# A change to a kernel

A Trainium2 kernel in raw Bass. Each change is traced through the code before it is run; then its result is given, and at the end why.

## The inputs

From the reference program:

~~~python
D_MODEL = 1024
BATCH = 1
SEQ = 512
DEPTH = 1
DEC_BATCH = 8
DEC_SEQ = 1
PAST_LEN = 2048
PAGE_SIZE = 128
HEAD_DIM = 64
N_HEADS = 8
N_KV_HEADS = 2
GROUP = N_HEADS // N_KV_HEADS
ATTN_WIDTH = N_HEADS * HEAD_DIM
KV_WIDTH = N_KV_HEADS * HEAD_DIM
POOL_WIDTH = D_MODEL - ATTN_WIDTH
POOL_WINDOWS = (2, 4, 8, 16)
POOL_GROUP = POOL_WIDTH // len(POOL_WINDOWS)
POOL_BUF = max(POOL_WINDOWS) - 1
IN_WIDTH = ATTN_WIDTH + 2 * KV_WIDTH + POOL_WIDTH
WINDOW = 128
ATTN_BLOCK = 128
N_BUCKETS = 32
MAX_EXACT = 16
REL_MAX_DIST = 128
N_EXPERTS = 32
TOP_K = 4
D_FF = D_MODEL
SWIGLU_LIMIT = 7.0
SWIGLU_ALPHA = 1.702
MOE_BLOCK = 128
EPS = 1e-6
NEG_INF = -1e30
kernel_name = "hybrid_swa_pool_moe_adaln_step"
_drawn_inputs = setup_inputs
def setup_inputs(seed: int = 0) -> dict:
    key = jax.random.key(seed)
    ks = jax.random.split(key, 26)
    def nrm(k, shape, scale):
        return jax.random.normal(k, shape, jnp.float32) * scale
    W_BUF = min(WINDOW, PAST_LEN)
    D = D_MODEL
    return {
        'x_prompt': nrm(ks[0], (BATCH, SEQ, D), 1.0),
        'x_sample': nrm(ks[1], (DEC_BATCH, DEC_SEQ, D), 1.0),
        'cache_k': nrm(ks[2], (DEPTH, DEC_BATCH, W_BUF, N_KV_HEADS, HEAD_DIM), 1.0),
        'cache_v': nrm(ks[3], (DEPTH, DEC_BATCH, W_BUF, N_KV_HEADS, HEAD_DIM), 1.0),
        'state_pool': nrm(ks[4], (DEPTH, DEC_BATCH, POOL_BUF, POOL_WIDTH), 1.0),
        'c_prompt': nrm(ks[5], (BATCH, D), 1.0),
        'c_sample': nrm(ks[6], (DEC_BATCH, D), 1.0),
        'rel_bias': nrm(ks[7], (N_BUCKETS, N_HEADS), 0.5),
        'norm_mix': 1.0 + nrm(ks[8], (DEPTH, D), 0.1),
        'w_ada': nrm(ks[9], (DEPTH, D, 6 * D), D ** -0.5),
        'b_ada': nrm(ks[10], (DEPTH, 6 * D), 0.02),
        'w_in': nrm(ks[11], (DEPTH, D, IN_WIDTH), D ** -0.5),
        'q_norm': 1.0 + nrm(ks[12], (DEPTH, HEAD_DIM), 0.1),
        'k_norm': 1.0 + nrm(ks[13], (DEPTH, HEAD_DIM), 0.1),
        'sinks': nrm(ks[14], (DEPTH, N_HEADS), 1.0),
        'w_pool': nrm(ks[15], (DEPTH, len(POOL_WINDOWS), POOL_GROUP, POOL_GROUP), POOL_GROUP ** -0.5),
        'pool_scale': 0.5 + nrm(ks[16], (DEPTH, POOL_WIDTH), 0.1),
        'w_out': nrm(ks[17], (DEPTH, D, D), D ** -0.5),
        'norm_ffn': 1.0 + nrm(ks[18], (DEPTH, D), 0.1),
        'w_router': nrm(ks[19], (DEPTH, D, N_EXPERTS), D ** -0.5),
        'b_router': nrm(ks[20], (DEPTH, N_EXPERTS), 0.01),
        'w1': nrm(ks[21], (DEPTH, N_EXPERTS, D, 2 * D_FF), D ** -0.5),
        'b1': nrm(ks[22], (DEPTH, N_EXPERTS, 2 * D_FF), 0.01),
        'w2': nrm(ks[23], (DEPTH, N_EXPERTS, D_FF, D), D_FF ** -0.5),
        'b2': nrm(ks[24], (DEPTH, N_EXPERTS, D), 0.01),
    }
def setup_inputs(seed=0):
    import zlib
    import numpy as np
    out = dict(_drawn_inputs(seed))
    spreads = {}
    factors = {'b1': 8.0, 'b2': 8.0}
    for name, (base, spread) in spreads.items():
        noise = np.random.default_rng([zlib.crc32(name.encode()), seed]).standard_normal(out[name].shape)
        drawn = base * np.exp(spread * noise) if base else spread * noise
        out[name] = __import__('jax').numpy.asarray(drawn.astype(out[name].dtype))
    for name, factor in factors.items():
        out[name] = (out[name] * factor).astype(out[name].dtype)
    return out
~~~

## The kernel

This version passes the check below. Parts that the changes do not touch are left out, as marked.

~~~python
from contextlib import ExitStack
import numpy as np
import concourse.bass as bass
from concourse import mybir
from concourse.alu_op_type import AluOpType as ALU
ACT = mybir.ActivationFunctionType
AX_X = mybir.AxisListType.X
F32, F32R, BF16, I32, U32 = (mybir.dt.float32, mybir.dt.float32r, mybir.dt.bfloat16, mybir.dt.int32,
                             mybir.dt.uint32)
P = 128
D = 1024
SEQ, NS = 512, 8
TOK = SEQ + NS
HD, NH, NKV, GROUP = 64, 8, 2, 4
# ... lines 15 to 20 left out
TP = SEQ // P
TT = TP + 1
ROWS = [P] * TP + [NS]
TURN = [0, 1, 2, TP, 3]
KC = D // P
LINE = 3 * P - 1
# ... lines 27 to 42 left out
N_ROWS = 3 * NE + 352
# ... lines 44 to 68 left out
for after, unit in zip(FREED, LOADS[RING:]):
# ... lines 70 to 87 left out
    total, at = [0] * RING, {}
    for unit in LOADS:
        total[SLOT[unit]] += 16 * unit_dmas(*unit)
        at[unit] = total[SLOT[unit]]
# ... lines 92 to 103 left out
def build(nc, i, o):
    m = Record()
    m.i, m.o = i, o
    with ExitStack() as ctx:
# ... lines 108 to 114 left out
        def at(name, shape, dt, offset):
            return nc.alloc_sbuf_tensor_at(name, shape, dt, offset=offset)
# ... lines 117 to 121 left out
        m.bank = [ctx.enter_context(nc.psum_tensor(f"bank{b}", [P, 512], F32)) for b in range(8)]
        m.ident = small("ident", [P, P])
# ... lines 124 to 128 left out
        m.vecsT = small("vecsT", [P, 12])
        m.modT = small("modT", [P, 16, 9])
        m.g1T = small("g1T", [P, KC, 9])
# ... lines 132 to 139 left out
        m.den = small("den", [P, NH])
        m.rden = small("rden", [P, NH])
        m.sinks_bc = small("sinks_bc", [P, NH])
# ... lines 143 to 150 left out
        m.bias64 = small("bias64", [64, P + 1])
# ... lines 152 to 164 left out
        m.w_in = at("w_in_sb", [P, KC, IN_W], F32, wproj0)
        m.w_out = at("w_out_sb", [P, KC, D], F32, wproj0)
        m.Kc = at("Kc", [P, NS, P], F32, raw0 + 6 * SLOT_B)
        m.relrep = at("relrep", [NE + 1, NH], F32, raw0 + 6 * SLOT_B)
        m.Vc = at("Vc", [P, NS, P], F32, raw0 + 6 * SLOT_B + 4096)
        H0 = raw0 + UNITS * SLOT_B
# ... lines 171 to 176 left out
        m.line = at("line", [NH, LINE], F32, raw0 + 4 * SLOT_B)
        m.late_rows = at("late_rows", [9, 4 * D], F32, raw0 + 4 * SLOT_B)
        m.crow = at("crow", [9, D], F32, raw0 + 4 * SLOT_B + 12288)
        m.ada_more = [at(f"ada_more{n}", [P, 2048], F32, H0 + place) for n, place in enumerate((81216, 89600, 41216))]
        m.bada_01 = at("bada_01", [9, 2 * D], F32, H0 + 68928)
        m.xs = at("xs", [P, TT, D], F32, H0)
        m.hT = at("hT", [P, KC, TOK], F32, H0 + 20480)
# ... lines 184 to 188 left out
        m.U = at("U", [P, 4, BUF + SEQ], F32, H0 + 52160)
        m.Us = at("Us", [P, 4, NS], F32, H0 + 60608)
        m.xn = at("xn", [P, 2, D], F32, H0 + 60736)
        m.bias = at("bias", [P, NH, 2 * P], F32, H0 + 60736)
        m.gm_s = at("gm_s", [NS, D], F32, H0 + 60736)
        m.g2_s = at("g2_s", [NS, D], F32, H0 + 64832)
        m.bb = at("bb", [NE, 3 * D], F32, H0 + 68928)
        m.bb_lo = at("bb_lo", [NE, 3 * D], F32R, H0 + 68928)
        m.Pb = (at("Pb_even", [P, NH, 2 * P], F32, H0 + 68928),
                at("Pb_odd", [P, NH, 2 * P], F32, raw0 + (UNITS - 1) * SLOT_B))
        m.zs = at("zs", [NS, 768], F32, H0 + 68928)
        m.KcT = at("KcT", [P, NS, P], F32, H0 + 78144)
        m.h2 = at("h2", [P, 2, D], F32, H0 + 68928)
        m.PT = at("PT", [P, 2, 512], F32, H0 + 77120)
        m.sT = at("sT", [P, 64], F32, H0 + 77120)
        m.P64 = at("P64", [64, P], F32, H0 + 77376)
        m.PTs = at("PTs", [P, 64], F32, H0 + 77888)
        m.attn = at("attn", [P, NH * HD], F32, H0 + 81216)
# ... lines 207 to 209 left out
        m.la = at("la", [P, BUF + SEQ], F32, H0 + 83264)
        m.lb = at("lb", [P, BUF + SEQ], F32, H0 + 85376)
        m.dT = at("dT", [P, SEQ], F32, H0 + 87488)
# ... lines 213 to 218 left out
        m.mrow = at("mrow", [9, 2, 512], F32, H0 + 101888)
        m.ulast = at("ulast", [BUF, PW], F32, H0 + 101888)
        m.uslast = at("uslast", [NS, PW], F32, H0 + 81216)
        m.w_router = at("w_router_sb", [P, KC, NE], F32, H0 + 87488)
        m.oh_s = at("oh_s_sb", [NE + 1, P + 1], F32, H0 + 105984)
        m.relb = at("relb", [NE + 1, NH], F32, H0 + 106528)
        m.rel64 = at("rel64", [NE + 1, NS, NH], F32, H0 + 106560)
# ... lines 226 to 261 left out
        m.rows = et("rows_sb", [P, N_ROWS])
# ... lines 263 to 322 left out
def head(nc, m):
    i, o, bank, sem = m.i, m.o, m.bank, m.sem
# ... lines 325 to 331 left out
    s.mt_tr = signal("mt_tr")
    s.modT_ready = signal("modT_ready")
    s.us_rows = signal("us_rows")
    s.zs_ready = signal("zs_ready")
# ... lines 336 to 343 left out
    win_in = [signal(f"win_in{n}") for n in range(4)]
# ... lines 345 to 351 left out
    s.vecs_ready = signal("vecs_ready")
# ... lines 353 to 360 left out
    s.xT_act = signal("xT_act")
    s.xT_dve = signal("xT_dve")
    s.ada_used = signal("ada_used")
    s.h_ready = signal("h_ready")
    s.rel_ready = signal("rel_ready")
    s.line_tr = signal("line_tr")
    s.line_ready = signal("line_ready")
    s.skew_out = signal("skew_out")
    s.bias_in = signal("bias_in")
    s.bias64_tr = signal("bias64_tr")
    s.bias64_ready = signal("bias64_ready")
    s.bb_hi_done = signal("bb_hi_done")
    s.bb_lo_done = signal("bb_lo_done")
    s.bb_out = signal("bb_out")
    s.z_ready = signal("z_ready")
    s.sq_ready = signal("sq_ready")
    s.vt_ready = signal("vt_ready")
# ... lines 378 to 381 left out
    s.qk_ready = signal("qk_ready")
# ... lines 383 to 387 left out
    s.Us_ready = signal("Us_ready")
# ... lines 389 to 424 left out
    s.mr_ready = signal("mr_ready")
# ... lines 426 to 459 left out
    ADA = 24
    CHUNKS = ADA // 2
    WHOLE = 8
    BB_ALL = 10 * 16
# ... lines 464 to 466 left out
    def ada_unit(n):
        a = ada_place(n)
# ... lines 469 to 475 stand in the diff
        if (p, u) in EARLY:
            raw, landed = m.early[p, u][:], m.early_in
        else:
            raw, landed = m.raw[:, SLOT[p, u], :], m.raw_in[SLOT[p, u]]
        if (p, u) == LAST_UNIT:
            f = 2 * (u - W1_UNITS)
            rows = w2[ds(e), f * P:(f + 2) * P, :].rearrange("e (p k) n -> p (e k) n", k=2)
            sp.dma_start(raw[:, 0:D], rows[:, 0, :]).then_inc(landed, 16)
            sp.dma_start(raw[:, D:2 * D], rows[:, 1, :]).then_inc(m.early_in, 16)
# ... lines 485 to 499 left out
    with nc.Block() as block:
        @block.sync
        def _(sp):
            sp.dma_start(m.crow[0:NS, :], i["c_sample"]).then_inc(s.c_in, 16)
            sp.dma_start(m.crow[NS:NS + 1, :], i["c_prompt"]).then_inc(s.c_in, 16)
            def load_x(t):
# ... lines 506 to 512 stand in the diff
                src = i["w_ada"][0, half * 512:(half + 1) * 512, c * 512:(c + 1) * 512]
                sp.dma_start(ada_unit(n).rearrange("p (k n) -> p k n", k=4),
                             src.rearrange("(k p) n -> p k n", p=P)).then_inc(ada_in[ada_place(n)], 16)
# ... lines 516 to 531 stand in the diff
                    sp.wait_ge(s.skew_out, 16)
                    sp.dma_start(m.late_rows[:], i["b_ada"][0:1, 2 * D:6 * D].to_broadcast([9, 4 * D])
                                 ).then_inc(s.bada_in, 16)
                if n in (12, 14, 16, 18):
                    if n == 12:
                        sp.wait_ge(s.z_ready, TT)
# ... lines 538 to 544 left out
            sp.wait_ge(s.bb_out, BB_ALL)
            sp.wait_ge(s.mod_out, 3 * 16)
            def load_bc(k, dst):
                sp.dma_start(dst[:], m.modd[k, NS:NS + 1, :].to_broadcast([P, D])).then_inc(s.bc_in, 16)
            sp.wait_ge(s.ada_used, ADA)
# ... lines 550 to 560 left out
            sp.wait_ge(s.bias64_tr, 1)
# ... lines 562 to 567 left out
            def store_rows(t):
                n = TURN.index(t)
                sp.wait_ge(s.h2_ready, n + 1)
                sp.dma_start(m.h2d[tok(t), :], m.h2[0:ROWS[t], n % 2, :]).then_inc(h2_free[n % 2], 16)
                sp.dma_start(y_rows(o, t), m.xs[0:ROWS[t], t, :]).then_inc(m.x1_out, 16)
# ... lines 573 to 587 left out
        def _(gp):
            gp.memset(m.ident[:], 0.0).then_inc(s.pad_ready, 1)
# ... lines 590 to 594 left out
            for dst, src in ((m.relb[0:NE, :], i["rel_bias"]),
# ... lines 596 to 600 left out
                gp.dma_start(dst, src).then_inc(s.small_in, 16)
# ... lines 602 to 611 left out
            for n in range(4):
                gp.wait_ge(win_in[n], 16)
            gp.wait_ge(s.mr_ready, WHOLE // 2)
            gp.dma_start(m.bb[:, 0:2 * D], i["b1"][0]).then_inc(s.bb_in, 16)
            gp.dma_start(m.bb[:, 2 * D:3 * D], i["b2"][0]).then_inc(s.bb_in, 16)
            for dst, src in ((m.sinks_bc[:], i["sinks"].to_broadcast([P, NH])),
# ... lines 618 to 622 left out
                gp.dma_start(dst, src).then_inc(s.small_in, 16)
            gp.dma_start(m.yd[tok(TP), :], m.zero[0:NS, :]).then_inc(s.zero_out, 16)
# ... lines 625 to 627 left out
            gp.wait_ge(s.line_ready, 1)
            gp.dma_start(m.skew.rearrange("h (p n) -> h p n", n=LINE),
                         m.line[:].unsqueeze(1).to_broadcast([NH, P, LINE])).then_inc(s.skew_out, 16)
# ... lines 631 to 638 left out
            rows = m.bd.rearrange("e (s l) c -> e s l c", l=2)
            gp.dma_start(rows[:, :, 0, :], m.bb_hi[:].rearrange("e (s c) -> e s c", c=512)).then_inc(s.bb_out, 16)
            gp.dma_start(rows[:, :, 1, :], m.bb_lo[:].rearrange("e (s c) -> e s c", c=512)).then_inc(s.bb_out, 16)
            for l, part in enumerate((m.bb_hi, m.bb_lo)):
                up, down = part[:, 0:2 * D], part[:, 2 * D:3 * D].rearrange("e (q c) -> e q c", c=256)
                of = m.bd_32.rearrange("e (a q l) c -> e a l q c", a=2, l=2)[:, :, l]
                for sec in range(2):
                    cols = slice(256 * sec, 256 * sec + 256)
                    gp.dma_start(of[:, 0, :, cols], up[:, D * sec:D * sec + D].rearrange("e (q c) -> e q c", c=256)
                                 ).then_inc(s.bb_out, 16)
                    gp.dma_start(of[:, 1, :, cols], down).then_inc(s.bb_out, 16)
            gp.wait_ge(s.bb_out, BB_ALL)
            gp.dma_start(m.nf[:], i["norm_ffn"].to_broadcast([9, D])).then_inc(s.nf_in, 16)
            gp.wait_ge(s.kv_in, 32)
            gp.wait_ge(s.qk_ready, TT)
            gp.wait_ge(s.vt_ready, TT)
# ... lines 655 to 660 left out
            gp.wait_ge(s.us_rows, 2)
            gp.dma_start(su[:, BUF - 1], m.uslast[:]).then_inc(s.new_out, 16)
# ... lines 663 to 665 left out
            for g, w in enumerate(WINDOWS):
# ... lines 667 to 669 left out
                while step < w:
                    dst = (m.la, m.lb)[k % 2]
# ... lines 672 to 716 left out
            gp.dma_start(m.rows[:], i["rows"].to_broadcast([P, N_ROWS])).then_inc(s.rows_in, 16)
# ... lines 718 to 721 left out
            for v, dst in ((0, m.gm_s), (2, m.g2_s), (1, m.s2_s)):
                gp.dma_start(dst[:], m.modd[v, 0:NS, :]).then_inc(s.bcs_in, 16)
# ... lines 724 to 729 left out
            for n, t in enumerate(TURN[:3]):
                R = ROWS[t]
# ... lines 732 to 744 left out
            gp.wait_ge(s.bb_out, BB_ALL)
        @block.scalar
        def _(act):
# ... lines 748 to 752 left out
            def norm_x(t):
                R = ROWS[t]
# ... lines 755 to 768 left out
            def take_x(t):
                act.wait_ge(s.x_tr, 2 * t + 1)
                R = ROWS[t]
                nc.scalar.copy(m.hT[:, 0:4, tok(t)],
                               bank[0][:].rearrange("p (k n) -> p k n", k=4)[:, :, 0:R]).then_inc(s.xT_act, 1)
# ... lines 774 to 778 left out
            act.wait_ge(s.ada_used, WHOLE)
            act.wait_ge(s.mr_ready, WHOLE // 2)
            act.wait_ge(s.bb_in, 32)
            nc.scalar.copy(m.bb_hi[:], m.bb[:]).then_inc(s.bb_hi_done, 1)
            def take_qT(t):
                act.wait_ge(s.qk_tr, t + 1)
                if not t:
                    act.wait_ge(s.zero_out, 16)
                nc.scalar.copy(m.qT[:, :, tok(t)],
                               bank[0][:].rearrange("p (k n) -> p k n", k=4)[:, :, 0:ROWS[t]]).then_inc(s.qT_ready, 1)
            def take_sample_rows():
# ... lines 790 to 805 stand in the diff
                nc.scalar.activation(m.sq[0:R, 512:640], zk[0:R, 0:KVW], ACT.Square).then_inc(s.sq_ready, 1)
                nc.scalar.copy(m.vt[0:R, t, :], zk[0:R, KVW:2 * KVW]).then_inc(s.vt_ready, 1)
                act.wait_ge(s.hss_ready, t + 1)
                if t:
                    act.wait_ge(s.qk_ready, t)
# ... lines 811 to 815 left out
            for g in range(4):
# ... lines 817 to 819 left out
                nc.scalar.copy(m.U[:, g, BUF:], bank[4 + g][:]).then_inc(s.U_ready, 1)
            def exps(t, heads):
# ... lines 822 to 825 left out
                c0 = 0 if t else P
                for h in heads:
                    row = m.Pb[t % 2][:, h, c0:]
                    e = nc.scalar.activation(row, row, ACT.Exp, bias=m.negm[:, h:h + 1], accum_out=m.den[:, h:h + 1])
                    if h % 2:
                        e.then_inc(s.p_ready, 1)
                if heads[-1] == NH - 1:
                    nc.scalar.activation(m.esink[:], m.esink[:], ACT.Exp).then_inc(s.e_ready, 1)
            def take_PT(t, pairs):
                for j in pairs:
# ... lines 836 to 838 left out
                    if t:
                        nc.scalar.copy(m.PT[:, j % 2, :], bank[j % 2][:]).then_inc(s.pt_ev, 1)
                    else:
                        nc.scalar.copy(m.PT[:, j % 2, :].rearrange("p (a b n) -> p a b n", a=2, b=2)[:, :, 1, :],
                                       bank[j % 2][:].rearrange("p (a b n) -> p a b n", a=2, b=2)[:, :, 1, :]
                                       ).then_inc(s.pt_ev, 1)
            def take_attn(t):
                act.wait_ge(s.at_tr, t + 1)
                nc.scalar.copy(m.mixT[:, 0:4, tok(t)],
                               bank[3][:].rearrange("p (k n) -> p k n", k=4)).then_inc(s.at_ev, 1)
            exps(0, range(NH))
            for t in range(TP):
# ... lines 851 to 857 left out
                if t < TP - 1:
                    exps(t + 1, range(4 if t else 0, NH))
                act.wait_ge(s.pm_ready, t + 1)
                nc.scalar.activation(m.mixT[:, 4 + t, 0:SEQ], bank[4][:], ACT.Copy,
                                     scale=m.vecsT[:, 8 + t:9 + t]).then_inc(s.pm_done, 1)
            take_attn(TP - 1)
            act.wait_ge(s.pms_ready, 1)
            for g in range(4):
                nc.scalar.activation(m.mixT[:, 4 + g, SEQ:TOK], bank[2][:, g * NS:(g + 1) * NS], ACT.Copy,
                                     scale=m.vecsT[:, 8 + g:9 + g]).then_inc(s.pms_done, 1)
# ... lines 868 to 877 left out
            def take_h2T(t):
                n = TURN.index(t)
                for half in range(2):
# ... lines 881 to 883 left out
                    nc.scalar.copy(m.h2T[:, 4 * half:4 * half + 4, 0:ROWS[t]],
                                   bank[half][:].rearrange("p (k n) -> p k n", k=4)[:, :, 0:ROWS[t]]
                                   ).then_inc(s.h2T_ready, 1)
            def store_rows(t):
                n = TURN.index(t)
                act.wait_ge(s.h2_ready, n + 1)
                act.dma_start(m.h2d[tok(t), :], m.h2[0:ROWS[t], n % 2, :]).then_inc(h2_free[n % 2], 16)
                act.dma_start(y_rows(o, t), m.xs[0:ROWS[t], t, :]).then_inc(m.x1_last, 16)
            def gate_exps(t):
                R = ROWS[t]
# ... lines 894 to 930 left out
        def _(v):
            steps = [0]
            def step(ins):
                ins.then_inc(s.vector_step, 1)
                steps[0] += 1
                v.wait_ge(s.vector_step, steps[0])
            v.memset(m.eps[:], EPS).then_inc(s.eps_ready, 1)
            v.wait_ge(s.vecs_tr, 1)
# ... lines 939 to 951 stand in the diff
                    added = v.tensor_tensor(row, row, ada_bank[c][32 * q:32 * q + 9, :], ALU.add)
                if c in (8, 9):
                    step(added)
                    v.wait_ge(s.nf_in, 16)
                    added = v.scalar_tensor_tensor(row, row, 1.0, m.nf[:, c % 2 * 512:c % 2 * 512 + 512], ALU.add,
                                                   ALU.mult)
                added.then_inc(s.mr_ready, 1)
            for t in range(TT):
                R = ROWS[t]
                v.wait_ge(s.rms_ready, t + 1)
                v.reciprocal(m.rstd[0:R, t:t + 1], m.rstd[0:R, t:t + 1]).then_inc(s.rstd_ready, 1)
                if t:
                    v.wait_ge(s.x_tr, 2 * t)
                    v.tensor_copy(m.hT[:, 4:8, tok(t - 1)],
                                  bank[1][:].rearrange("p (k n) -> p k n", k=4)).then_inc(s.xT_dve, 1)
                if t in (2, TP):
                    mod_row(t // 2 - 1)
            v.wait_ge(s.x_tr, 2 * TT)
            v.tensor_copy(m.hT[:, 4:8, tok(TP)],
                          bank[1][:].rearrange("p (k n) -> p k n", k=4)[:, :, 0:NS]).then_inc(s.xT_dve, 1)
# ... lines 972 to 998 stand in the diff
                v.wait_ge(s.qk_tr, t + 1)
# ... lines 1000 to 1008 stand in the diff
                v.tensor_reduce(m.hss[0:R, :], m.sq[0:R, :].rearrange("p (h d) -> p h d", d=HD), AX_X,
                                ALU.add).then_inc(s.hss_ready, 1)
# ... lines 1011 to 1015 left out
                v.tensor_tensor(m.qn[0:R, :].rearrange("p (h d) -> p h d", d=HD),
                                zq[0:R, :].rearrange("p (h d) -> p h d", d=HD),
                                m.hrs[0:R, 0:NH].unsqueeze(2).to_broadcast([R, NH, HD]), ALU.mult)
                keys = m.kn[0:R, t // TP, :].rearrange("p (g d) -> p g d", d=HD)
                v.tensor_tensor(keys, zk[0:R, 0:KVW].rearrange("p (g d) -> p g d", d=HD),
                                m.hrs[0:R, NH:].unsqueeze(2).to_broadcast([R, NKV, HD]), ALU.mult).then_inc(s.kn_raw, 1)
                v.wait_ge(s.kn_raw, 2 * t + 1)
                v.tensor_tensor(m.qn[0:R, :].rearrange("p (h d) -> p h d", d=HD),
                                m.qn[0:R, :].rearrange("p (h d) -> p h d", d=HD),
                                m.qn_bc[0:R, :].unsqueeze(1).to_broadcast([R, NH, HD]), ALU.mult)
                v.tensor_tensor(keys, keys, m.kn_bc[0:R, :].unsqueeze(1).to_broadcast([R, NKV, HD]),
                                ALU.mult).then_inc(s.kn_raw, 1)
                v.wait_ge(s.kn_raw, 2 * t + 2)
                v.tensor_copy(m.kd[0:R, :, 0, :], keys)
                v.tensor_copy(m.kd[0:R, :, 1, :], keys).then_inc(s.qk_ready, 1)
                if t:
# ... lines 1032 to 1038 stand in the diff
            v.wait_ge(s.spT_ready, 1)
            for g, w in enumerate(WINDOWS):
                step(v.tensor_reduce(m.dTs[:, g, :], m.spT[:, g, :, BUF + 1 - w:], AX_X, ALU.add))
            v.wait_ge(s.Us_ready, 1)
            step(v.tensor_tensor(m.dTs[:], m.dTs[:], m.Us[:], ALU.add))
            for g, w in enumerate(WINDOWS):
                v.scalar_tensor_tensor(m.dTs[:, g, :], m.dTs[:, g, :], 1.0 / w, m.Us[:, g, :], ALU.mult,
                                       ALU.subtract).then_inc(s.dTs_ready, 1)
            def scores(t):
                c0 = 0 if t else P
                if not t:
                    v.wait_ge(s.bias_in, NH * 16)
                for j in range(4):
                    v.wait_ge(s.sc_ready, 4 * t + j + 1)
                    g, odd = j // 2, j % 2
                    heads = slice(4 * g + odd, 4 * g + odd + 3, 2)
                    if t >= 2:
                        v.wait_ge(s.pt_tr, 4 * (t - 2) + 2 * g + 2)
                    v.scalar_tensor_tensor(m.Pb[t % 2][:, heads, c0:],
                                           bank[4 + j][:].rearrange("p (a n) -> p a n", a=2)[:, :, c0:],
                                           HD ** -0.5, m.bias[:, heads, c0:], ALU.mult,
                                           ALU.add).then_inc(s.sc_used, 1)
            def maxima(t):
                c0 = 0 if t else P
                v.wait_ge(s.sc_used, 4 * t + 4)
                step(v.tensor_reduce(m.m8[:], m.Pb[t % 2][:, :, c0:], AX_X, ALU.max))
# ... lines 1065 to 1073 left out
            def normed(t):
# ... lines 1075 to 1081 left out
                v.tensor_tensor(m.attn[:].rearrange("p (h d) -> p h d", d=HD),
                                bank[3][:].rearrange("p (h d) -> p h d", d=HD),
                                m.rden[:].unsqueeze(2).to_broadcast([P, NH, HD]), ALU.mult).then_inc(s.attn_ready, 1)
            v.wait_ge(s.bb_out, BB_ALL)
# ... lines 1086 to 1089 left out
            for t in range(TP):
# ... lines 1091 to 1093 left out
                mod_row(2 * t + 4)
# ... lines 1095 to 1103 left out
            for g in range(NKV):
                for q in range(GROUP):
                    src = 64 * (q % 2)
                    v.tensor_copy(m.qsT[64 * g:64 * g + 64, g, :, q],
                                  m.qT[src:src + 64, 2 * g + q // 2, SEQ:TOK]).then_inc(s.qs_ready, 1)
            v.wait_ge(s.ur_tr, 1)
            v.tensor_copy(m.ulast[:], bank[0][0:BUF, :]).then_inc(s.ur_ready, 1)
            def sample_softmax():
                v.wait_ge(s.s_tr, 1)
                v.wait_ge(s.bias64_ready, 1)
# ... lines 1114 to 1116 left out
                v.tensor_tensor(m.s64[:, 0:1], m.s64[:, 0:1], m.bias64[:, P:P + 1], ALU.max).then_inc(s.s_step, 1)
                v.wait_ge(s.s_step, 1)
                v.tensor_scalar(m.s64[:, 1:2], m.s64[:, 0:1], -1.0, None, ALU.mult).then_inc(s.s_step, 1)
                v.tensor_tensor(m.s64[:, 3:4], m.bias64[:, P:P + 1], m.s64[:, 0:1], ALU.subtract).then_inc(s.s_step, 1)
# ... lines 1121 to 1157 left out
            def mixed(t):
# ... lines 1159 to 1167 left out
                for a in range(parts):
                    cs = slice(D // parts * a, D // parts * (a + 1))
# ... lines 1170 to 1207 left out
        def _(pe):
            mm, tr = nc.tensor.matmul, nc.tensor.transpose
            pe.wait_ge(s.ident_ready, 1)
            pe.wait_ge(s.vecs_in, 2 * 16)
            tr(bank[7][:, 0:12], m.vrow[:], m.ident[0:12, 0:12]).then_inc(s.vecs_tr, 1)
            pe.wait_ge(s.c_act, 1)
            for k in range(KC):
                last = tr(bank[6][:, 9 * k:9 * k + 9], m.crow[:, k * P:(k + 1) * P], m.ident[0:9, 0:9])
# ... lines 1216 to 1224 stand in the diff
                for k in range(4):
                    last = mm(ada_bank[c][32 * k:32 * k + 9, :], m.cT[:, 4 * half + k, :],
                              ada_unit(n)[:, k * 512:(k + 1) * 512], start=half == 0, stop=half == 1)
                last.then_inc(s.ada_used, 1)
            def turn_x(t):
                R = ROWS[t]
                pe.wait_ge(s.xn_ready, t + 1)
                for half in range(2):
                    if t:
                        pe.wait_ge((s.xT_act, s.xT_dve)[half], t)
                    for k in range(4):
                        c = 4 * half + k
# ... lines 1237 to 1260 stand in the diff
                R = ROWS[t]
                pe.wait_ge(s.qk_ready, t + 1)
                if t:
                    pe.wait_ge(s.qT_ready, t)
                    pe.wait_ge(s.kT_ready, t)
                else:
                    pe.wait_ge(s.xT_act, TT)
                    pe.wait_ge(s.xT_dve, TT)
                for c in range(4):
                    tr(bank[0][:, c * P:c * P + R], m.qn[0:R, c * P:(c + 1) * P], m.ident[0:R, 0:R])
                for g in range(NKV):
# ... lines 1272 to 1316 stand in the diff
                last.then_inc(s.u_ready, 1)
# ... lines 1318 to 1324 stand in the diff
            for g in range(4):
                last = tr(bank[0][:, g * 120:(g + 1) * 120], m.sp[:, g * P:(g + 1) * P], m.ident[0:120, 0:120])
            last.then_inc(s.sp_tr, 1)
            def score(t, banks=range(4)):
                c0 = 0 if t else P
                pe.wait_ge(s.qT_ready, t + 1)
                pe.wait_ge(s.kT_ready, t + 1)
                for g in range(2):
                    pair = [j for j in banks if j // 2 == g]
                    for j in pair:
# ... lines 1335 to 1340 left out
                        if j == 3 and t >= 2:
                            pe.wait_ge(s.mr_ready, 2 * t + 2)
                    for a in range(2):
                        for j in pair:
                            half = slice(64 * (j % 2), 64 * (j % 2) + 64)
                            last = mm(bank[4 + j][:, a * 256 + c0:a * 256 + 256], m.qT[half, 2 * g + a, tok(t)],
                                      m.kT[half, g, t * P - P + c0:t * P + P], start=True, stop=True)
                            if a:
                                last.then_inc(s.sc_ready, 1)
            def turn_P(t, j):
# ... lines 1351 to 1356 left out
                for a in range(2):
                    for kb in range(0 if t else 1, 2):
                        last = tr(bank[j % 2][:, (2 * a + kb) * P:(2 * a + kb + 1) * P],
                                  m.Pb[t % 2][:, 2 * j + a, kb * P:(kb + 1) * P], m.ident[:])
                last.then_inc(s.pt_tr, 1)
            def values(t, j):
                pe.wait_ge(s.pt_ev, 4 * t + j + 1)
                if not j:
                    if t:
                        pe.wait_ge(s.at_ev, t)
                    else:
                        pe.wait_ge(s.Us_ready, 1)
# ... lines 1369 to 1423 left out
            def sample_scores():
                pe.wait_ge(s.dTs_ready, 4)
                pe.wait_ge(s.mr_ready, CHUNKS)
# ... lines 1427 to 1430 left out
                pe.wait_ge(s.qs_ready, NH)
# ... lines 1432 to 1498 left out
            tr(bank[3][0:64, 0:P], m.sT[:], m.ident[:]).then_inc(s.s_tr, 1)
            mix_out(1, 5, KC)
            pe.wait_ge(s.s_norm, 1)
            tr(bank[3][:, 0:64], m.P64[:], m.ident[0:64, 0:64]).then_inc(s.s_ptr, 1)
# ... lines 1503 to 1533 left out
def experts(nc, m):
    bank, i, o = m.bank, m.i, m.o
# ... lines 1536 to 1560 left out
    def tok(t):
        return slice(t * P, t * P + ROWS[t])
# ... lines 1563 to 1574 left out
    def gate_up(c, h, at=(0, 1)):
# ... lines 1576 to 1603 left out
    def g_columns(c):
# ... lines 1605 to 1607 left out
        for q in range(max(n, 2)):
            rows = slice(0, P) if n == 1 else slice(q * P // n, (q + 1) * P // n)
# ... lines 1610 to 1621 left out
    with nc.Block() as block:
        @block.sync
        def _(sp):
# ... lines 1625 to 1654 left out
            sp.dma_start(m.yfs[:], quarters(m.yd[tok(TP), :])).then_inc(y_in, 16)
# ... lines 1656 to 1659 left out
        def _(gp):
            limit = {n: gp.to_reg(TOK * n - 1) for n in (1, 2, 4)}
            y_limit = {n: gp.to_reg(SEQ * n - 1) for n in (1, 2, 4)}
            def load_bias(e, buf, c):
                rows, table = (16, m.bd_32) if c == "D" else (12, m.bd)
# ... lines 1665 to 1751 left out
            def one(x):
# ... lines 1753 to 1773 left out
                for rows, cols, g in g_columns("B"):
                    gp.tensor_tensor(m.ostg[rows, cols], m.ost[rows, cols], g, ALU.mult).then_inc(wide_scaled, 1)
# ... lines 1776 to 1787 left out
        def _(act):
            def take_x(c, g, buf, before, split):
# ... lines 1790 to 1792 left out
                nc.scalar.copy(to[:, k:k + n, :].rearrange("p k n -> p (k n)"), bank[6][:, 0:n * P]).then_inc(x_ev, 1)
# ... lines 1794 to 1906 left out
        def _(v):
            steps = [0]
            def step(ins):
                ins.then_inc(rank_step, 1)
                steps[0] += 1
                v.wait_ge(rank_step, steps[0])
            def row(at, n):
                return m.rows[:, at:at + n]
            def one_hot(p):
# ... lines 1916 to 1924 left out
                if parts == 1:
                    v.tensor_tensor(m.oh[:, :, 0:n], at.unsqueeze(2).to_broadcast([P, TT, n]),
                                    slot.unsqueeze(1).to_broadcast([P, TT, n]), ALU.is_equal).then_inc(oh_ready, 1)
# ... lines 1928 to 2083 left out
            v.tensor_reduce(m.slot_gate[:, 0, 0:1], bank[6][:, 8:11].unsqueeze(1), AX_X, ALU.add).then_inc(gates_ready, 1)
# ... lines 2085 to 2161 left out
        def _(pe):
            tr = nc.tensor.transpose
            def mm(out, lhsT, rhs, start=False, stop=False):
                return nc.tensor.matmul(out, lhsT, rhs, start=start, stop=stop, skip_group_check=True)
# ... lines 2166 to 2422 left out
def constants():
    bucket = distance_bucket()
    line = np.zeros((NE + 1, 3 * P), np.float32)
# ... lines 2426 to 2434 left out
    rows = np.zeros((1, N_ROWS), np.float32)
# ... lines 2436 to 2450 left out
    for sec in range(3):
        for half in range(2):
            row = 4 * sec + 2 * half
            sel_row[row:row + 2, 2 * sec + half] = 1.0
            sel[row:row + 2, sec, 64 * half:64 * half + 64] = 1.0
    for q in range(4):
        for down in range(2):
            row = 8 * down + 2 * q
# ... lines 2459 to 2475 left out
~~~

## The check

Each version is built for the chip and then run in the instruction-level simulator with its race detector on. The run must end, and the outputs must be finite and agree with the reference within bounds. A version can fail by a data race, a semaphore race, a deadlock, NaN or inf, wrong values, a read of memory that it has not written, or a refusal by the build. The simulator fills memory that was never written with NaN and refuses most reads of bytes that still belong to an earlier tile.

## Change 1, to the kernel above

~~~diff
--- before.py
+++ after.py
@@ -469,7 +469,14 @@
         return m.raw[:, a, :] if a < ADA_SLOTS else m.ada_more[a - ADA_SLOTS][:]
     def ada_landed(n):
         return 16 * (1 + sum(ada_place(k) == ada_place(n) for k in range(n)))
-    ada_bank = [bank[2 + c % 2] if c < 4 else bank[2 + 5 * (c % 2)] for c in range(CHUNKS)]
+    FIRST = (0, 2, 1, 3)
+    ada_bank = [bank[(2, 1, 3, 1)[c]] if c < 4 else bank[2 + 5 * (c % 2)] for c in range(CHUNKS)]
+    def chunk_of(n):
+        return FIRST[n // 2] if n < WHOLE else n // 2
+    def z_q(t):
+        return bank[4 + t][:]
+    def z_kv(t):
+        return bank[2 + t // 2][:, 256 * (t % 2):256 * (t % 2) + 256]
     def tok(t):
         return slice(t * P, t * P + ROWS[t])
     def load_unit(sp, e, p, u):
@@ -506,7 +513,7 @@
                 src = i["x_prompt"][0, tok(t), :] if t < TP else i["x_sample"].rearrange("b t d -> (b t) d")
                 sp.dma_start(m.xs[0:ROWS[t], t, :], src).then_inc(x_in[t], 16)
             def load_ada(n):
-                c, half = n // 2, n % 2
+                c, half = chunk_of(n), n % 2
                 earlier = [k for k in range(n) if ada_place(k) == ada_place(n)]
                 if earlier:
                     sp.wait_ge(s.ada_used, earlier[-1] + 1)
@@ -516,16 +523,20 @@
             def store_mod(k):
                 sp.wait_ge(s.mr_ready, 2 * k + 6)
                 sp.dma_start(m.modd[k], m.late_rows[:, k * D:(k + 1) * D]).then_inc(s.mod_out, 16)
-            for t in range(TT):
-                load_ada(t)
-                load_x(t)
-            load_ada(TT)
-            for n in range(TT + 1, WHOLE):
-                load_ada(n)
-            for n in range(4):
+            def load_w_in(n):
                 sp.dma_start(m.w_in[:, 2 * n:2 * n + 2, :],
                              i["w_in"][0, 2 * n * P:(2 * n + 2) * P, :].rearrange("(k p) n -> p k n", p=P)
                              ).then_inc(win_in[n], 16)
+            for n, rows in enumerate(((0,), (1,), (2, 3), (TP,))):
+                for t in rows:
+                    load_x(t)
+                load_ada(n)
+            load_w_in(0)
+            load_w_in(1)
+            for n in range(4, WHOLE):
+                load_ada(n)
+            load_w_in(2)
+            load_w_in(3)
             for n in range(WHOLE, ADA):
                 load_ada(n)
                 if n == WHOLE + 2:
@@ -790,16 +801,16 @@
                 act.wait_ge(s.bb_out, BB_ALL)
                 for g, c0, c1, dst in ((0, 0, 320, m.zs[:, 0:320]), (1, 0, 320, m.zs[:, 320:640]),
                                        (2, 0, 128, m.zs[:, 640:768])):
-                    nc.scalar.copy(dst, bank[3][32 * g:32 * g + NS, c0:c1]).then_inc(s.zs_ready, 1)
-                nc.scalar.copy(m.uslast[:, 0:192], bank[3][64:64 + NS, 128:320]).then_inc(s.us_rows, 1)
-                nc.scalar.copy(m.uslast[:, 192:512], bank[3][96:96 + NS, 0:320]).then_inc(s.us_rows, 1)
+                    nc.scalar.copy(dst, bank[2][32 * g:32 * g + NS, c0:c1]).then_inc(s.zs_ready, 1)
+                nc.scalar.copy(m.uslast[:, 0:192], bank[2][64:64 + NS, 128:320]).then_inc(s.us_rows, 1)
+                nc.scalar.copy(m.uslast[:, 192:512], bank[2][96:96 + NS, 0:320]).then_inc(s.us_rows, 1)
                 act.wait_ge(s.zs_ready, 3)
             for t in range(TT):
-                R, zq, zk = ROWS[t], bank[4 + 2 * (t % 2)], bank[5 + 2 * (t % 2)]
+                R = ROWS[t]
                 act.wait_ge(s.z_ready, t + 1)
                 if t == TP:
                     take_sample_rows()
-                    zq, zk = m.zs[:, 0:512], m.zs[:, 512:768]
+                zq, zk = (z_q(t), z_kv(t)) if t < TP else (m.zs[:, 0:512], m.zs[:, 512:768])
                 if t:
                     act.wait_ge(s.hss_ready, t)
                 nc.scalar.activation(m.sq[0:R, 0:512], zq[0:R, :], ACT.Square).then_inc(s.sq_ready, 1)
@@ -939,13 +950,14 @@
             v.tensor_copy(m.vecsT[:], bank[7][:, 0:12]).then_inc(s.vecs_ready, 1)
             v.wait_ge(s.c_tr, 1)
             v.tensor_copy(m.cT[:].rearrange("p k n -> p (k n)"), bank[6][:, 0:72]).then_inc(s.cT_ready, 1)
-            def mod_row(c):
-                v.wait_ge(s.ada_used, 2 * c + 2)
+            def mod_row(n):
+                c = chunk_of(2 * n)
+                v.wait_ge(s.ada_used, 2 * n + 2)
                 v.wait_ge(s.bada_in, 16 if c < 4 else 32)
-                if c in (2, 3):
-                    v.wait_ge(s.mt_tr, c - 1)
+                if n in (2, 3):
+                    v.wait_ge(s.mt_tr, n - 1)
                 shift = m.bada_01[:, c * 512:c * 512 + 512] if c < 4 else m.late_rows[:, (c - 4) * 512:(c - 3) * 512]
-                row = m.mrow[:, c % 2, :] if c < 4 else shift
+                row = m.mrow[:, n % 2, :] if c < 4 else shift
                 added = v.tensor_tensor(row, ada_bank[c][0:9, :], shift, ALU.add)
                 for q in range(1, 4):
                     step(added)
@@ -972,27 +984,32 @@
             v.wait_ge(s.small_in, 7 * 16)
             v.wait_ge(s.pad_ready, 2)
             v.tensor_copy(m.relrep[:], m.relb[:]).then_inc(s.rel_ready, 1)
+            def modulate(half):
+                ks = slice(4 * half, 4 * half + 4)
+                v.wait_ge(s.mt_tr, 2 * half + 2)
+                v.tensor_copy(m.modT[:].rearrange("p (s h b) n -> p s h (b n)", s=2, h=2)[:, :, half, :],
+                              bank[(7, 0)[half]][:, 0:144].rearrange("p (s h n) -> p s h n", s=2, h=2)[:, :, half, :]
+                              ).then_inc(s.modT_ready, 1)
+                v.wait_ge(s.modT_ready, half + 1)
+                v.wait_ge(s.vecs_ready, 1)
+                step(v.scalar_tensor_tensor(m.g1T[:, ks, :], m.modT[:, 8 + 4 * half:12 + 4 * half, :], 1.0,
+                                            m.vecsT[:, ks].unsqueeze(2).to_broadcast([P, 4, 9]), ALU.add, ALU.mult))
+                v.wait_ge(s.xT_act, TT)
+                v.wait_ge(s.xT_dve, TT)
+                for k in range(4 * half, 4 * half + 4):
+                    v.tensor_scalar(m.hT[:, k, 0:SEQ], m.hT[:, k, 0:SEQ], m.g1T[:, k, 8:9], m.modT[:, k, 8:9],
+                                    ALU.mult, ALU.add).then_inc(s.h_ready, 1)
+            modulate(0)
+            v.wait_ge(s.line_tr, 1)
+            v.tensor_copy(m.line[:], bank[6][0:NH, 0:LINE]).then_inc(s.line_ready, 1)
+            v.wait_ge(s.bias64_tr, 1)
+            v.tensor_copy(m.bias64[:], bank[6][0:64, 0:P + 1]).then_inc(s.bias64_ready, 1)
             mod_row(2)
             mod_row(3)
-            v.wait_ge(s.mt_tr, 4)
-            v.tensor_copy(m.modT[:].rearrange("p c n -> p (c n)"), bank[7][:, 0:144]).then_inc(s.modT_ready, 1)
-            v.wait_ge(s.modT_ready, 1)
-            v.wait_ge(s.vecs_ready, 1)
-            step(v.scalar_tensor_tensor(m.g1T[:], m.modT[:, 8:16, :], 1.0,
-                                        m.vecsT[:, 0:8].unsqueeze(2).to_broadcast([P, 8, 9]), ALU.add, ALU.mult))
-            v.wait_ge(s.xT_act, TT)
-            v.wait_ge(s.xT_dve, TT)
-            for k in range(KC):
-                v.tensor_scalar(m.hT[:, k, 0:SEQ], m.hT[:, k, 0:SEQ], m.g1T[:, k, 8:9], m.modT[:, k, 8:9],
-                                ALU.mult, ALU.add).then_inc(s.h_ready, 1)
-                if k == 1:
-                    v.wait_ge(s.line_tr, 1)
-                    v.tensor_copy(m.line[:], bank[6][0:NH, 0:LINE]).then_inc(s.line_ready, 1)
+            modulate(1)
             step(v.tensor_tensor(m.hT[:, :, SEQ:TOK], m.hT[:, :, SEQ:TOK], m.g1T[:, :, 0:NS], ALU.mult))
             v.tensor_tensor(m.hT[:, :, SEQ:TOK], m.hT[:, :, SEQ:TOK], m.modT[:, 0:8, 0:NS],
                             ALU.add).then_inc(s.h_ready, 1)
-            v.wait_ge(s.bias64_tr, 1)
-            v.tensor_copy(m.bias64[:], bank[6][0:64, 0:P + 1]).then_inc(s.bias64_ready, 1)
             v.wait_ge(s.bb_hi_done, 1)
             v.tensor_tensor(m.bb_lo[:], m.bb[:], m.bb_hi[:].bitcast(F32), ALU.subtract).then_inc(s.bb_lo_done, 1)
             def take_kT(t):
@@ -1000,9 +1017,8 @@
                 v.tensor_copy(m.kT[:, :, tok(t)], bank[1][:, 0:2 * P].rearrange("p (k n) -> p k n", k=2)
                               [:, :, 0:ROWS[t]]).then_inc(s.kT_ready, 1)
             for t in range(TT):
-                R, zq, zk = ROWS[t], bank[4 + 2 * (t % 2)], bank[5 + 2 * (t % 2)]
-                if t == TP:
-                    zq, zk = m.zs[:, 0:512], m.zs[:, 512:768]
+                R = ROWS[t]
+                zq, zk = (z_q(t), z_kv(t)) if t < TP else (m.zs[:, 0:512], m.zs[:, 512:768])
                 v.wait_ge(s.sq_ready, 2 * t + 2)
                 if t:
                     v.wait_ge(s.hrs_ready, t)
@@ -1032,7 +1048,7 @@
                     take_kT(t - 1)
             take_kT(TP)
             v.wait_ge(s.us_tr, 1)
-            v.tensor_copy(m.Us[:].rearrange("p g n -> p (g n)"), bank[3][:, 0:4 * NS]).then_inc(s.Us_ready, 1)
+            v.tensor_copy(m.Us[:].rearrange("p g n -> p (g n)"), bank[2][:, 0:4 * NS]).then_inc(s.Us_ready, 1)
             v.wait_ge(s.sp_tr, 1)
             v.tensor_copy(m.spT[:].rearrange("p g b t -> p g (b t)"),
                           bank[0][:, 0:480].rearrange("p (g n) -> p g n", g=4)).then_inc(s.spT_ready, 1)
@@ -1216,9 +1232,13 @@
             last.then_inc(s.c_tr, 1)
             pe.wait_ge(s.cT_ready, 1)
             def ada(n):
-                c, half = n // 2, n % 2
+                c, half = chunk_of(n), n % 2
                 pe.wait_ge(ada_in[ada_place(n)], ada_landed(n))
-                if not half and c >= 2:
+                if n == 4:
+                    pe.wait_ge(s.xT_dve, TT)
+                if n == 6:
+                    pe.wait_ge(s.mr_ready, 3)
+                if not half and c >= 4:
                     pe.wait_ge(s.mr_ready, c - 1)
                 if not half and c >= 4 and c % 2:
                     pe.wait_ge(s.sc_used, 4 * min((c - 1) // 2, TP))
@@ -1237,24 +1257,21 @@
                         last = tr(bank[half][:, k * P:k * P + R], m.xn[0:R, t % 2, c * P:(c + 1) * P],
                                   m.ident[0:R, 0:R])
                     last.then_inc(s.x_tr, 1)
-            def turn_mod(c):
-                pe.wait_ge(s.mr_ready, c + 1)
+            def turn_mod(n):
+                c = chunk_of(2 * n)
+                pe.wait_ge(s.mr_ready, n + 1)
                 for b in range(4):
-                    last = tr(bank[7][:, (4 * c + b) * 9:(4 * c + b + 1) * 9], m.mrow[:, c % 2, b * P:(b + 1) * P],
-                              m.ident[0:9, 0:9])
+                    last = tr(bank[7 if n < 2 else 0][:, (4 * c + b) * 9:(4 * c + b + 1) * 9],
+                              m.mrow[:, n % 2, b * P:(b + 1) * P], m.ident[0:9, 0:9])
                 last.then_inc(s.mt_tr, 1)
             for t in range(TT):
-                ada(t)
-                if t == TP:
+                if t < TP:
+                    ada(t)
+                else:
                     pe.wait_ge(s.vecs_ready, 1)
                     turn_mod(0)
                 turn_x(t)
-            ada(TT)
-            turn_mod(1)
-            ada(6)
-            turn_mod(2)
-            ada(7)
-            turn_mod(3)
+            pe.wait_ge(s.rel_ready, 1)
             def bias_lines():
                 mm(bank[6][0:NH, 0:LINE], m.relrep[:], m.oh_line[:, 0:LINE], start=True, stop=True).then_inc(s.line_tr, 1)
             def turn_qk(t):
@@ -1272,45 +1289,49 @@
                     last = tr(bank[1][:, g * P:g * P + R], m.kd[0:R, g, :, :].rearrange("p a d -> p (a d)"),
                               m.ident[0:R, 0:R])
                 last.then_inc(s.qk_tr, 1)
-            pe.wait_ge(s.rel_ready, 1)
+            def project(t, half):
+                for k in range(4 * half, 4 * half + 4):
+                    if not t:
+                        if not k % 2:
+                            pe.wait_ge(win_in[k // 2], 16)
+                        pe.wait_ge(s.h_ready, k + 1)
+                    mm(z_q(t), m.hT[:, k, tok(t)], m.w_in[:, k, 0:512], start=(k == 0), stop=(k == KC - 1))
+                    last = mm(z_kv(t), m.hT[:, k, tok(t)], m.w_in[:, k, 512:768], start=(k == 0 and not t % 2),
+                              stop=(k == KC - 1), skip_group_check=True)
+                if half:
+                    last.then_inc(s.z_ready, 1)
+            bias_lines()
+            turn_mod(1)
             pe.wait_ge(s.modT_ready, 1)
-            for t in range(TT):
-                R, b = ROWS[t], 4 + 2 * (t % 2)
-                if t == 1:
-                    pe.wait_ge(s.line_ready, 1)
-                    mm(bank[6][0:64, 0:P + 1], m.rel64[:].rearrange("p b h -> p (b h)"), m.oh_s[:], start=True,
-                       stop=True).then_inc(s.bias64_tr, 1)
-                    pe.wait_ge(s.bias64_ready, 1)
-                if t == TP:
-                    pe.wait_ge(s.h_ready, KC + 1)
-                if t == TP:
-                    pe.wait_ge(s.mr_ready, 4)
-                    for k in range(KC):
-                        for g in range(4):
-                            last = mm(bank[3][32 * g:32 * g + R, 0:320], m.hT[:, k, tok(t)],
-                                      m.w_in[:, k, 320 * g:320 * g + 320], start=(k == 0), stop=(k == KC - 1))
-                    last.then_inc(s.z_ready, 1)
-                    turn_qk(t - 1)
-                    continue
-                if t >= 2:
-                    pe.wait_ge(s.qk_ready, t - 1)
-                    pe.wait_ge(s.vt_ready, t - 1)
-                for k in range(KC):
-                    if not t:
-                        if not k:
-                            bias_lines()
-                        pe.wait_ge(win_in[k // 2], 16)
-                        pe.wait_ge(s.h_ready, k + 1)
-                    mm(bank[b][0:R, :], m.hT[:, k, tok(t)], m.w_in[:, k, 0:512], start=(k == 0), stop=(k == KC - 1))
-                    last = mm(bank[b + 1][0:R, 0:256], m.hT[:, k, tok(t)], m.w_in[:, k, 512:768], start=(k == 0),
-                              stop=(k == KC - 1))
-                last.then_inc(s.z_ready, 1)
+            project(0, 0)
+            pe.wait_ge(s.line_ready, 1)
+            mm(bank[6][0:64, 0:P + 1], m.rel64[:].rearrange("p b h -> p (b h)"), m.oh_s[:], start=True,
+               stop=True).then_inc(s.bias64_tr, 1)
+            ada(4)
+            ada(5)
+            project(1, 0)
+            turn_mod(2)
+            ada(6)
+            ada(7)
+            pe.wait_ge(s.bias64_ready, 1)
+            project(2, 0)
+            turn_mod(3)
+            project(3, 0)
+            for t in range(TP):
+                project(t, 1)
                 if t:
                     turn_qk(t - 1)
+            pe.wait_ge(s.h_ready, KC + 1)
+            pe.wait_ge(s.vt_ready, 2)
+            pe.wait_ge(s.qk_ready, 2)
+            for k in range(KC):
+                for g in range(4):
+                    last = mm(bank[2][32 * g:32 * g + NS, 0:320], m.hT[:, k, tok(TP)],
+                              m.w_in[:, k, 320 * g:320 * g + 320], start=(k == 0), stop=(k == KC - 1))
+            last.then_inc(s.z_ready, 1)
+            turn_qk(TP - 1)
             for g in range(4):
-                if not g % 2:
-                    pe.wait_ge(s.vt_ready, 3 + g // 2)
-                    pe.wait_ge(s.qk_ready, 3 + g // 2)
+                pe.wait_ge(s.qk_ready, g + 1)
                 for k in range(KC):
                     last = mm(bank[4 + g][:], m.w_in[:, k, 768 + g * P:768 + (g + 1) * P], m.hT[:, k, 0:SEQ],
                               start=(k == 0), stop=(k == KC - 1))
@@ -1318,7 +1339,7 @@
             turn_qk(TP)
             pe.wait_ge(s.us_rows, 2)
             for g in range(4):
-                last = tr(bank[3][:, g * NS:(g + 1) * NS], m.uslast[:, g * P:(g + 1) * P], m.ident[0:NS, 0:NS])
+                last = tr(bank[2][:, g * NS:(g + 1) * NS], m.uslast[:, g * P:(g + 1) * P], m.ident[0:NS, 0:NS])
             last.then_inc(s.us_tr, 1)
             pe.wait_ge(s.qT_ready, TT)
             pe.wait_ge(s.small_in, 12 * 16)
~~~

### Trace

1. Hunks in order.
 - `FIRST`, `chunk_of`, `ada_bank`: chunks 0, 2, 1, 3 are computed in that order, in banks 2, 3, 1, 1. `z_q(t)` is bank 4+t. `z_kv(t)` is half of bank 2 (t=0,1) or bank 3 (t=2,3).
 - SP loads: x rows, ada 0..3, w_in 0..1, ada 4..7, w_in 2..3.
 - ACT: sample rows are read from bank 2, and `zq, zk` come from the new helpers.
 - DVE `mod_row(n)`: position n, chunk c, row `n % 2`.
 - DVE `modulate(half)`: reads bank 7 then bank 0, and writes `modT`, `g1T` and `hT`. The line and bias64 copies move.
 - DVE z loop and the Us copy from bank 2.
 - PE: waits in `ada`, banks in `turn_mod`, `project(t, half)`, the sample product and `us` transposes in bank 2.

2. Chunk indices. For n=0..7, `chunk_of` gives 0,0,2,2,1,1,3,3. `turn_mod(0)` writes bank 7 columns 0:36 and `turn_mod(1)` (c=2) writes 72:108. `turn_mod(2)` (c=1) writes bank 0 columns 36:72 and `turn_mod(3)` writes 108:144. With s=2, h=2, `modulate(0)` takes 0:36 and 72:108, and `modulate(1)` takes 36:72 and 108:144. All of those were written. `modT` chunks 0..3 and 8..11 go to half 0, which matches `m.modT[:, 8 + 4 * half:12 + 4 * half, :]` and `m.vecsT[:, ks]`. The values are right.

3. Is mrow overwritten too early? `mod_row(2)` waits `mt_tr` 1 and `mod_row(3)` waits `mt_tr` 2, so the row at `n % 2` has been transposed. Closed.

4. Does bank 1 still hold x transposes at `ada(4)`? `pe.wait_ge(s.xT_dve, TT)` covers its reader. `ada(6)` reuses bank 1 for c=3 and waits `mr_ready` 3, which follows `mod_row(2)`. Bank 0 at `turn_mod(2)`: PE has already passed `h_ready` 1 in `project(0, 0)`, and DVE issued those after `v.wait_ge(s.xT_act, TT)`. Closed.

5. Can the start-up deadlock?
 - DVE `mod_row(0)` needs `ada_used` 2 and `mod_row(1)` needs 4. PE runs `ada(0..3)` before `turn_mod(0)`.
 - PE then runs `bias_lines` and `turn_mod(1)` (`mr_ready` 2), giving `mt_tr` 2. DVE `modulate(0)` gives `modT_ready` 1 and `h_ready` 4.
 - PE `project(0, 0)` needs `win_in` 0,1 and `h_ready` up to 4. DVE gives `line_ready`, PE gives `bias64_tr`, DVE gives `bias64_ready`.
 - PE `ada(4)`, `ada(5)` make `ada_used` 6, so `mod_row(2)` gives `mr_ready` 3. `turn_mod(2)` and `ada(6)`, `ada(7)` follow. `mod_row(3)` gives 4, and `turn_mod(3)` gives `mt_tr` 4.
 - `modulate(1)` brings `h_ready` to 8, and the sample step brings it to 9 = KC+1.
 SP has w_in 0,1 ahead of ada 4, and w_in 2,3 are first needed in `project(0, 1)`. The body of `ada_place` is left out, but a wait on an earlier unit stays behind work already possible. No cycle appears.

6. Banks 6 and 7 as z_q. `project(2, 0)` writes bank 6 after `bias64_ready`. `project(3, 0)` writes bank 7 after `modT_ready` 1, the last read there. Both are ordered.

7. Accumulation in the shared kv banks. `project(0, 0)` starts bank 2 at k=0, and the Trainium skill's PSUM page says this clears bits over the whole 2 KiB bank in the written quadrants. `project(1, 0)` at k=0 has start False, finds columns 256:512 clear and overwrites. No later start lands in bank 2 until the sample product. Bank 3 behaves likewise with t=2, 3. `skip_group_check=True` stands on the kv products. The sums are right.

8. Are reads of the shared kv bank kept apart from PE writes? Second halves on PE:
 `for t in range(TP): project(t, 1)` then `if t: turn_qk(t - 1)`.
 For t=0, the last product increments `z_ready` to 1. There is no `turn_qk`, so `project(1, 1)` is issued next. Its inner waits are all under `if not t`, so it waits on nothing. It writes `z_kv(1)` = bank 2 columns 256:512 on 128 partitions, four times.
 ACT meanwhile passes `act.wait_ge(s.z_ready, t + 1)` with value 1. It squares bank 4, then runs `nc.scalar.activation(m.sq[0:R, 512:640], zk[0:R, 0:KVW], ACT.Square)` with zk = bank 2 columns 0:256, and then the `vt` copy from the same bank.
 Nothing orders these two ACT reads against the four bank 2 writes of `project(1, 1)`.

9. Do the disjoint columns save it? The skill's PSUM page puts a collision at bank × 32-partition quadrant, not at address: a TensorE write beside a ScalarE read of disjoint columns raises PSUM_COLLISION. Here all four quadrants coincide. The old code gave tile 0 banks 4, 5 and tile 1 banks 6, 7, and waited `qk_ready` and `vt_ready` before returning to a bank at t=2. Those waits went with the removed block.

10. The same pair again in bank 3. After `project(2, 1)`, `z_ready` is 3 and PE goes to `turn_qk(1)`, which waits `qk_ready` 2. It then runs `project(3, 1)`, writing bank 3 columns 256:512. ACT's reads of `z_kv(2)` need only `z_ready` 3 and `hss_ready` 2, and DVE's key product reads that bank too. `qk_ready` 2 says nothing about tile 2, so this pair is open as well.

11. Sample product in bank 2: `vt_ready` 2 and `qk_ready` 2 cover ACT and DVE for tiles 0 and 1. U products in bank 4+g wait `qk_ready` g+1, which follows both the squares and the query product of tile g. These are closed.

12. Bank 2 now holds the `us` transposes read under `Us_ready`, and `ada(8)` (c=4) also writes bank 2. Its printed waits are `mr_ready` 3 and its load. Its call site is left out, so whether `Us_ready` is met first is undecided and carries no weight.

13. Weighing. Values, bits and progress all hold. The fault met first is step 8: PE writes bank 2 for tile 1 while ACT reads bank 2 for tile 0, with no semaphore between them. The byte ranges are disjoint, so the forecast depends on the check treating a bank as the unit, as its mention of PSUM bank conflicts suggests. A race report on bank 2 is expected, and bank 3 would follow.

Verdict before the run: it fails with a data race (chance of passing: 35 in 100).

### Result

The version failed with a data race.

~~~text
PsumBankConflict: PSUM bank conflict (core 0): Activation READ(bank2) and the earlier PE WRITE(bank2) both use PSUM bank 2, partitions 0-31, and nothing orders them: the earlier instruction is PE instruction #147 and engine Activation is only synchronized with PE instructions through #139.
Prior Instruction I-1651 :  PE Matmult out=[dt.float32@bank2_set+256:[[512, 128], [1, 256]]] in=[dt.float32@w_in_sb_80_set+9472:[[10240, 128], [1, 256]], dt.float32@hT_98_set+3768:[[4160, 128], [1, 128]]] start_tensor_calc=False stop_tensor_calc=True tile_size=(128, 128) tile_position=(0, 0)  update:S[z_ready]++1
Current Instruction I-629 : ACT Activation out=[dt.float32@sq_122_set+512:[[640, 128], [1, 128]]] in=[dt.float32@bank2_set:[[512, 128], [1, 128]], 0, 1, 0] func=ActivationFunctionType.Square  update:S[sq_ready]++1
~~~

## Trying a fix

Step 8, with step 10 for bank 3: PE #147, `project(1, 1)`, writes `bank2_set+256` while Activation I-629 reads `bank2_set`, synchronized only through #139. Alternating kv banks separates neighbouring tiles, DVE reads included; reuse then needs `vt_ready`. Step 12's open `ada(8)` gets `Us_ready`.

~~~diff
--- before.py
+++ after.py
@@ -477,5 +477,5 @@
         return bank[4 + t][:]
     def z_kv(t):
-        return bank[2 + t // 2][:, 256 * (t % 2):256 * (t % 2) + 256]
+        return bank[2 + t % 2][:, 256 * (t // 2):256 * (t // 2) + 256]
     def tok(t):
         return slice(t * P, t * P + ROWS[t])
@@ -1235,4 +1235,6 @@
                 c, half = chunk_of(n), n % 2
                 pe.wait_ge(ada_in[ada_place(n)], ada_landed(n))
+                if n == WHOLE:
+                    pe.wait_ge(s.Us_ready, 1)
                 if n == 4:
                     pe.wait_ge(s.xT_dve, TT)
@@ -1297,5 +1299,5 @@
                         pe.wait_ge(s.h_ready, k + 1)
                     mm(z_q(t), m.hT[:, k, tok(t)], m.w_in[:, k, 0:512], start=(k == 0), stop=(k == KC - 1))
-                    last = mm(z_kv(t), m.hT[:, k, tok(t)], m.w_in[:, k, 512:768], start=(k == 0 and not t % 2),
+                    last = mm(z_kv(t), m.hT[:, k, tok(t)], m.w_in[:, k, 512:768], start=(k == 0 and t < 2),
                               stop=(k == KC - 1), skip_group_check=True)
                 if half:
@@ -1319,10 +1321,12 @@
             project(3, 0)
             for t in range(TP):
+                if t >= 2:
+                    pe.wait_ge(s.vt_ready, t - 1)
                 project(t, 1)
                 if t:
                     turn_qk(t - 1)
             pe.wait_ge(s.h_ready, KC + 1)
-            pe.wait_ge(s.vt_ready, 2)
-            pe.wait_ge(s.qk_ready, 2)
+            pe.wait_ge(s.vt_ready, 3)
+            pe.wait_ge(s.qk_ready, 3)
             for k in range(KC):
                 for g in range(4):
~~~

Tiles 0 and 2 share bank 2, tiles 1 and 3 bank 3. `turn_qk(t - 2)` and `vt_ready` t-1 precede `project(t, 1)` on reuse, and the sample product waits for tile 2. Starts at t below 2 clear each bank before its second half is first written. The waits need only work already issued, so no cycle is expected. Left-out lines may still hide another conflict or an overlap of the moved loads. Chance of passing: 80 in 100.

The patched version passed the check.

The run confirms that the patched version passes; it was not run on a chip. The patch cures the fault: neighbouring tiles' kv products no longer share a bank, and reuse waits for the readers. The new `vt_ready` wait stands before the `z_q` products of tiles 2 and 3 too. The waits before DVE's key product are left out, so the print does not show whether the `qk_ready` wait in `turn_qk(t - 2)` already implies it. The `Us_ready` wait rests on the left-out call site of `ada(8)`; no run tested that hunk alone, so its need is not proven.

## Why change 1 failed

The rule that decides the case is in the message and in the Trainium skill's PSUM page: the unit is a bank within a quadrant, so disjoint columns do not separate two engines. Before the change, tiles 0 and 1 had separate banks, and PE waited on `qk_ready` and `vt_ready` before it reused one.

A chip would be exposed too: the PSUM page measured PSUM_COLLISION and wrong reads for a TensorE write beside a ScalarE read at disjoint columns. That overlap was not run here.

The trace in hindsight. The forecast was right. Step 8 decided it, and step 9 supplied the bank × quadrant rule. One remark is false: step 13 says that the check mentions PSUM bank conflicts, but the check lists a data race among its failures and never names a PSUM bank. The forecast does not fall with it, since the PSUM page supplies the rule.

The result settles the doubt in step 13 on whether the checker takes a bank as its unit. It does not show the bank 3 pair of step 10. By the code that pair is real, and the patched version lacks it: tile 3's kv writes wait for `vt_ready` 2 and, through `turn_qk(1)`, for `qk_ready` 2, which free tile 1, and tile 2 sits in bank 2.

The trace also passed over a pair of reads. ACT squares tile 1's kv half after `hss_ready` 1, which comes before DVE's key product of tile 0, and in the failing version both read bank 2. The PSUM page counts a ScalarE read beside a VectorE read in one bank and quadrant as a collision too. The patched version puts them in different banks.

Step 5 leaned on the unprinted `ada_place`, and step 12 left the `ada(8)` call site undecided. The failing run got past `ada(7)` to PE #147 in `project(1, 1)`, so the start-up did not deadlock up to there; it does not settle the `ada(8)` call site. The passing run shows that the patched version makes progress, but not whether `Us_ready` was already met at `ada(8)`, since the patch adds that wait.

To carry over. When a change packs two tiles' matmul outputs into halves of one PSUM bank, on the same 32-partition quadrants, check every later PE write to either half against the ScalarE and VectorE reads of the other, and the reads of those two engines against each other, since disjoint columns do not separate them.
